# A change to a kernel

A Trainium2 kernel in raw Bass. Each change is traced through the code before it is run; then its result is given, and at the end why.

## The inputs

From the reference program:

~~~python
D_MODEL = 1024
BATCH = 1
SEQ = 256
DEPTH = 1
CHUNK = 64
HG_HEADS = 8
HG_DK = 64
HG_DV = 64
HG_WIDTH = HG_HEADS * HG_DK
CONV_WIDTH = 512
CONV_K = 3
N_BRANCH = 2
PEER_HEADS = 8
PEER_NKEYS = 128
PEER_N = PEER_NKEYS * PEER_NKEYS
PEER_QDIM = 256
PEER_HALF = PEER_QDIM // 2
PEER_TOPK = 16
PEER_BLOCK = 128
EPS = 1e-6
IN_SPLITS = [HG_WIDTH] * 4 + [CONV_WIDTH] * 3 + [N_BRANCH * D_MODEL]
IN_COLS = sum(IN_SPLITS)
DEPTH_2 = 2
HEAD_DIM = 64
SB_HEADS = 8
SB_WIDTH = SB_HEADS * HEAD_DIM
POOL_WINDOWS = (2, 4, 8, 16)
POOL_WIDTH = D_MODEL // 2
POOL_GROUP = POOL_WIDTH // len(POOL_WINDOWS)
EVEN_IN = 3 * SB_WIDTH + POOL_WIDTH
EVEN_MIX = SB_WIDTH + POOL_WIDTH
MOBA_HEADS = D_MODEL // HEAD_DIM
MOBA_WIDTH = MOBA_HEADS * HEAD_DIM
MOBA_BLOCK = 256
MOBA_TOPK = 3
MOBA_QCHUNK = 16
Q_BLOCK = 128
D_FF = 2816
N_EVEN = (DEPTH_2 + 1) // 2
N_ODD = DEPTH_2 // 2
RMS_EPS = 1e-6
_drawn_inputs = setup_inputs
def setup_inputs(seed=0):
    out = dict(first_inputs(seed))
    for name, value in second_inputs(seed + 1).items():
        if name != "x":
            out[name + "_2"] = value
    return out
def setup_inputs(seed=0):
    import zlib
    import numpy as np
    out = dict(_drawn_inputs(seed))
    spreads = {}
    factors = {'hg_lb_logits': 3.942, 'hg_out_norm_g': 3.575, 'norm_ffn_g': 2.842}
    for name, (base, spread) in spreads.items():
        noise = np.random.default_rng([zlib.crc32(name.encode()), seed]).standard_normal(out[name].shape)
        drawn = base * np.exp(spread * noise) if base else spread * noise
        out[name] = __import__('jax').numpy.asarray(drawn.astype(out[name].dtype))
    for name, factor in factors.items():
        out[name] = (out[name] * factor).astype(out[name].dtype)
    return out
~~~

## The kernel

This version passes the check below. Parts that the changes do not touch are left out, as marked.

~~~python
from contextlib import ExitStack
import numpy as np
import concourse.bass as bass
from concourse import mybir
from concourse.alu_op_type import AluOpType as ALU
STOP = None
ACT = mybir.ActivationFunctionType
AX_X = mybir.AxisListType.X
F32 = mybir.dt.float32
F32R = mybir.dt.float32r
U32 = mybir.dt.uint32
BF16 = mybir.dt.bfloat16
P = 128
T = 256
D = 1024
KT = D // P
TT = T // P
# ... lines 18 to 20 left out
NKEYS = 128
# ... lines 22 to 25 left out
D_FF = 2816
FT = D_FF // P
# ... lines 28 to 30 left out
RING = 4
# ... lines 32 to 39 left out
ENDS = {"mix": "w_out", "peer": "peer", "ffn0": "ffn0", "even": "even_out", "ffn1": "ffn1",
# ... lines 41 to 81 left out
SHUFFLED = {"even_in": 16, "qkv": 16}
EARLY, U_BUFFERS = 20, 4
EARLY_IN_CHOICE = 10
EARLY_AT = {7: 0, 10: 1, 12: 2, 15: 3}
EARLY_AT_END = 3
GATES_AT = 10
LOOP_STEPS = NKEYS - EARLY
# ... lines 89 to 91 left out
RAW, W_HI, W_LO = 0, RING * D, 2 * RING * D
H_HI = 3 * RING * D
H_LO = H_HI + KT * T
MID = H_LO + KT * T
COLS = MID + 5 * 2 * T
ONES = COLS + P
RSTD = ONES + 2 * P
# ... lines 99 to 109 left out
def stream_plan():
    names = [n for n, _ in STREAM]
    end = names.index(ENDS[STOP or "all"]) + 1
    first, at = {}, 0
    for name, n in STREAM[:end]:
        first[name] = at
# ... lines 116 to 119 left out
def ring_plan():
    first, at = stream_plan()
    if "peer" not in first:
        return first, at
    after = first["peer"] + 2 * NKEYS
# ... lines 125 to 136 left out
def build(nc, stream, x_in, cols_in, ones_in, keys_in, wpool_in, mixc_in, attc_in, out):
    first, NSLAB = ring_plan()
# ... lines 139 to 142 left out
    at = 0
    for name, n in (("w_in", 44), ("branch", 8), ("w_out", 8), ("wquery", 16), ("even_in", 16),
                    ("pooled", 4), ("even_out", 8), ("qkv", 24), ("w_o", 8)):
        if name in first or name == "pooled" and "even_in" in first:
            tile_at[name] = at
            at += n
    def source(n):
        if 8 <= n < 16:
            return n + 4 if n < MIX_V else n - 4
        i = n - first.get("qkv", NSLAB)
        if 0 <= i < V_SLABS:
            return n - i + 8 * (i % 2) + i // 2 + EARLY
        i = n - first.get("even_in", NSLAB)
        if 0 <= i < POOL_SLABS:
# ... lines 157 to 162 stand in the diff
            return first["peer"] + min(2 * (n - first["peer"] - LOOP_STEPS) + 2, 2 * NKEYS - 1)
        return n
    def second_slab(s):
# ... lines 166 to 173 stand in the diff
                return borrowed[j - tile_at[name]]
        return tile[:, 2 * (j % 2) + half, :]
    def pair_buf(c, tt):
        return tile[:, 2 * (c // 2 % 2) + tt, :]
    def reads(engine, j):
        return sum(r == engine for r in readers[:j + 1])
    with ExitStack() as ctx:
        def sb(name, at, shape, dt=F32):
            return nc.alloc_sbuf_tensor_at(name, [P] + shape, dt, offset=BASE + 4 * at)
        def sem(name):
            return ctx.enter_context(nc.semaphore(name))
        raw = sb("raw", RAW, [RING, D])
        w_hi = sb("w_hi", W_HI, [RING, D], F32R)
        w_lo = sb("w_lo", W_LO, [RING, D], F32R)
# ... lines 188 to 190 left out
        scaled = sb("scaled", MID, [2, 2 * T])
        hid = sb("hid", MID + 4 * T, [2, T])
# ... lines 193 to 196 left out
        ones, iota = lane[:, 0, :], lane[:, 1, :]
        rstd = sb("rstd", RSTD, [T])
# ... lines 199 to 211 left out
        A = ARENA + 6656
# ... lines 213 to 231 left out
        S = sb("S", A + 19520, [4, 4, P])
# ... lines 233 to 236 left out
        X = sb("X", ARENA + 2560, [2, 4, T])
        osq = sb("osq", ARENA + 4608, [4, T])
        final_rms = sb("final_rms", EYE + P, [TT])
        final_diag = sb("final_diag", A + 9232, [TT, P])
# ... lines 241 to 283 left out
        asp = sb("asp", A + 7232, [HEADS, 3 * P])
        win = sb("win", ARENA + 2560, [2, PAD + T])
        pooled = sb("pooled", ARENA + 4608, [4, T])
        bq = sb("bq", A, [KT, T])
        bk = sb("bk", A + 2048, [KT, T])
# ... lines 289 to 294 stand in the diff
        front = ctx.enter_context(nc.psum_tensor("front", [P, 2, 2 * T], F32))
# ... lines 296 to 301 stand in the diff
        lo_ready = sem("slab_lo_ready")
        slab_used = sem("slab_used")
        pool_done = sem("pool_products_done")
        tile_read = {"act": sem("tile_read_by_act"), "dve": sem("tile_read_by_dve")}
        x_landed = [sem(f"x_half{i}_landed") for i in range(2)]
# ... lines 307 to 322 left out
        token_diag_ready = sem("token_norm_diagonal_ready")
        token_spread = sem("token_norm_spread_over_features")
# ... lines 325 to 328 left out
        bank_done = sem("output_bank_done")
# ... lines 330 to 335 left out
        scaled_ready = sem("front_scaled")
        lows_out = sem("front_low_products_copied")
        parts_added = sem("front_parts_added")
        last_front = sem("last_expert_slab_of_loop_done")
        h32_ready = sem("norm_h32")
        nh_hi = sem("norm_h_hi")
        nh_lo = sem("norm_h_lo")
        gate_ready = sem("gate_ready")
        first_gates = sem("first_gate_scaled")
# ... lines 345 to 350 stand in the diff
        gained_by_act = sem("x_of_last_pairs_times_gain")
        forget_ready = sem("forget_ready")
        q_ready = sem("mixer_queries_scaled")
        logf_ready = sem("logf_ready")
        lb_diff = sem("lb_diff")
# ... lines 356 to 444 left out
        SUM_AT = {"mlp": tile[:, 0, :], "project": front[:, 0, 0:T]}
# ... lines 446 to 459 left out
        def _(sp):
# ... lines 461 to 469 left out
            def load(n):
                sp.wait_ge(slab_used if n < RING + PLAIN else lo_ready, n + 1 - RING)
                sp.dma_start(raw[:, n % RING, :], stream[source(n), :, :]).then_inc(landed[n % RING], 16)
            def steady(a, b, shift=0):
                with sp.Fori(a // RING, b // RING) as turn:
                    for s in range(RING):
                        sp.wait_ge(lo_ready, turn * RING + (s + 1 - RING))
                        sp.dma_start(raw[:, s, :], stream[bass.ds(turn * RING + (s + shift), 1), :, :]
                                     .rearrange("a p n -> (a p) n")).then_inc(landed[s], 16)
            def load_early(j):
                if j >= U_BUFFERS:
                    sp.wait_ge(early_used, j + 1 - U_BUFFERS)
                of = first["peer"] + 2 * (LOOP_STEPS + j) - 1
                sp.dma_start(early_u[:, j % U_BUFFERS, :], stream[of, :, :]).then_inc(early_landed[j % U_BUFFERS], 16)
            def bring_back(s):
                if s >= LOOP_STEPS + 4:
                    sp.wait_ge(hid_ready, s - 3)
                sp.dma_start(early_buf(s), early_dram[s - LOOP_STEPS, :, :]).then_inc(early_back[s % 4], 16)
            def store_early(j):
                if j + U_BUFFERS < EARLY:
                    load_early(j + U_BUFFERS)
                sp.wait_ge(early_ready, j + 1)
                sp.dma_start(early_dram[j, :, :], early_out[:, j % 2, :]).then_inc(early_stored[j % 2], 16)
# ... lines 493 to 496 left out
            sp.wait_ge(slab_used, first["branch"] + 1)
# ... lines 498 to 507 left out
            sp.wait_ge(pick_used, T)
            at = seconds_alone // RING * RING
            steady(first["peer"] + RING, at)
            for n in range(at, seconds_alone):
                load(n)
            for half in early_stored:
                sp.wait_ge(half, 8 * EARLY)
            for s in range(LOOP_STEPS, LOOP_STEPS + 4):
                bring_back(s)
            for s in range(LOOP_STEPS - 1, NKEYS):
                load(second_slab(s))
# ... lines 519 to 536 stand in the diff
                             (h32 if STOP is None else x)[:, k:k + 2, :]).then_inc(out_done, 16)
            sp.wait_ge(out_done, 16 * (KT // 2))
        @block.gpsimd
        def _(pool):
            for q in range(1, N_NORMS):
                if q == 2:
                    for n in range(first["wquery"] + RING, first["peer"] + RING):
                        pool.wait_ge(lo_ready, n)
                        pool.wait_ge(hi_ready, n + 1)
                        nc.gpsimd.tensor_tensor(w_lo[:, n % RING, :], raw[:, n % RING, :],
                                                w_hi[:, n % RING, :].bitcast(F32),
                                                ALU.subtract).then_inc(lo_ready, 1)
# ... lines 549 to 562 left out
        def _(act):
            own = [0]
            def link(ins):
                ins.then_inc(act_own, 1)
                own[0] += 1
                act.wait_ge(act_own, own[0])
            def split_hi(n, turn=None, per=0):
                if turn is None and n >= NSLAB:
                    return
                s = n % RING
                loads = n // RING + 1
                if turn is None:
                    act.wait_ge(landed[s], 16 * loads)
                    if n >= RING:
                        act.wait_ge(slab_used, n + 1 - RING)
                else:
                    act.wait_ge(landed[s], turn * (16 * per // RING) + 16 * loads)
                    act.wait_ge(slab_used, turn * per + (n + 1 - RING))
                nc.scalar.copy(w_hi[:, s, :], raw[:, s, :]).then_inc(hi_ready, 1)
# ... lines 582 to 611 left out
            def mlp(func, n0, steps, fronts_, done, after_first=None, split_two=True):
# ... lines 613 to 642 left out
                def last_step(s, n):
                    k = s % 2
                    act.wait_ge(slab_used, n + 1)
                    nc.scalar.copy(scaled[:, k, 0:T], fronts[:, 0, T:2 * T]).then_inc(lows_out, 1)
                    act.wait_ge(scaled_ready, done + s + 1)
                    nc.scalar.activation(scaled[:, k, 0:T], scaled[:, k, 0:T], func).then_inc(gate_ready, 1)
                    split_hi(n + RING)
                    act.wait_ge(hid_ready, done + s + 1)
                    nc.scalar.copy(mid_hi[:, k, :], hid[:, k, :]).then_inc(mid_hi_ready, 1)
                    split_hi(n + 1 + RING)
                    split_hi(n + 2 + RING)
                def first_step(n):
# ... lines 655 to 657 left out
                    act.wait_ge(first_gates, (done - NKEYS) // FT + 1)
                    nc.scalar.activation(scaled[:, k, 0:T], scaled[:, k, 0:T], func).then_inc(gate_ready, 1)
                    act.wait_ge(hid_ready, done + 1)
                    nc.scalar.copy(mid_hi[:, k, :], hid[:, k, :]).then_inc(mid_hi_ready, 1)
# ... lines 662 to 670 left out
                turns = 4 if fronts_ == 2 else 2
# ... lines 672 to 677 left out
                loops = (steps - begin - (1 if fronts_ == 2 else 2)) // turns
                with act.Fori(0, loops) as turn:
                    for c in range(turns):
                        step(begin + c, m + c * per_step, turn, turns)
                        split_hi(m + c * per_step + fronts_ + RING, turn, turns * per_step)
                for s in range(begin + loops * turns, steps):
                    m = n + (s - 1) * per_step
                    if fronts_ == 2 and s == steps - 1:
                        last_step(s, m)
                        continue
# ... lines 688 to 693 stand in the diff
            for half in range(2):
                act.wait_ge(x_landed[half], 16)
                for k in (4 * half, 4 * half + 1):
                    g = COL["norm_mix_g"] + k
                    nc.scalar.activation(h0[:, k, :], x[:, k, :], ACT.Copy, scale=cols[:, g:g + 1])\
                        .then_inc(h0_by["act"], 1)
                if half == 0:
# ... lines 701 to 704 left out
            for k in range(0, KT, 2):
                act.wait_ge(h32_ready, k // 2 + 1)
                nc.scalar.copy(h_hi[:, k:k + 2, :], h32[:, k:k + 2, :]).then_inc(nh_hi, 2)
# ... lines 708 to 710 left out
            for i in range(44):
# ... lines 712 to 725 left out
                else:
                    act.wait_ge(slab_used, n + i + 1)
# ... lines 728 to 762 left out
            if "peer" in first:
# ... lines 764 to 797 left out
                def gate_rows(t, b):
                    for c in range(1, 4):
                        to = pick_rows(b, 0)[:, c, :]
# ... lines 801 to 836 left out
            def turn_x():
                eps = cols[:, COL["eps"]:COL["eps"] + 1]
                nc.scalar.activation(token_rms[:, 0:1], eps, ACT.Sqrt)
                for tt in range(TT):
                    act.wait_ge(bank_done, 2 * tt + 1)
                    nc.scalar.copy(x_tokens[:, tt, 0:D // 2], banks[:, 2 * tt, :]).then_inc(x_tokens_by_act, 1)
# ... lines 843 to 856 left out
            done = NKEYS
            attc_loaded = False
            for kind, i in layer_stages():
# ... lines 860 to 866 left out
                else:
# ... lines 868 to 870 left out
                    split_hi(late)
                    if kind == "ffn":
                        split_hi(first[f"ffn{i}"] + RING)
                        split_hi(first[f"ffn{i}"] + 1 + RING)
                    root(q)
                if not attc_loaded:
                    attc_loaded = True
                    nc.scalar.dma_start(attc[:, :], attc_in).then_inc(attc_sem, 16)
# ... lines 879 to 885 stand in the diff
                    def ln_one_plus(g, steps):
                        of = slice(4 * g, 4 * g + 4)
                        for step in steps:
                            if step == 0:
                                act.wait_ge(z_read, 4 * g + 4)
                                link(nc.scalar.activation(asp[:, of, :], az[:, of, :], ACT.Abs))
                            elif step == 1:
                                link(nc.scalar.activation(asp[:, of, :], asp[:, of, :], ACT.Exp, scale=-1.0))
# ... lines 894 to 901 left out
                    for i in range(16):
                        if i == EVEN_V:
                            stick_exp(0)
                        act.wait_ge(slab_used, n + i + 1)
# ... lines 906 to 926 left out
                    for a in (4, 6):
                        act.wait_ge(tile_read["dve"], reads("dve", tile_at["pooled"] + a - 3))
                        nc.scalar.copy(y_hi[:, a:a + 2, :], y32[:, a:a + 2, :]).then_inc(y_hi_ready, 1)
# ... lines 930 to 1011 left out
        def _(dve):
            own = [0]
            def link(ins):
                ins.then_inc(dve_own, 1)
                own[0] += 1
                dve.wait_ge(dve_own, own[0])
            def split_lo(n, turn=None, per=0):
                if turn is None and n >= NSLAB:
                    return
                s = n % RING
                dve.wait_ge(hi_ready, n + 1 if turn is None else turn * per + (n + 1))
                nc.vector.tensor_tensor(w_lo[:, s, :], raw[:, s, :], w_hi[:, s, :].bitcast(F32),
                                        ALU.subtract).then_inc(lo_ready, 1)
            def col(name, i=0):
                return cols[:, COL[name] + i:COL[name] + i + 1]
            def add_squares(q):
                to = sq
# ... lines 1029 to 1047 left out
            def r_columns(count):
                dve.wait_ge(r_turned, count)
                to = banks[:, 3, 0:T:P] if count == 1 else front[:, 1, 0:T:P]
# ... lines 1051 to 1070 left out
            def mlp(n0, steps, fronts_, done, after_first=None, split_two=True):
                per_step = fronts_ + 1
                def step(s, n, turn=None, turns=0):
# ... lines 1074 to 1082 left out
                    if fronts_ == 2:
                        r = r.unsqueeze(1).broadcast_to([P, 2, T])
                        to = scaled[:, k, :].rearrange("p (a t) -> p a t", a=2)
# ... lines 1086 to 1137 left out
                def first_step(n):
                    k = 0
                    dve.wait_ge(slab_used, n + 2)
                    nc.vector.tensor_tensor(scaled[:, k, 0:T], fronts[:, k, 0:T], rstd[:, :], ALU.mult)\
                        .then_inc(first_gates, 1)
                    nc.vector.tensor_tensor(scaled[:, k, T:2 * T], fronts[:, k, T:2 * T], rstd[:, :], ALU.mult)\
                        .then_inc(scaled_ready, 1)
                    dve.wait_ge(scaled_ready, done + 1)
                    dve.wait_ge(gate_ready, done + 1)
                    nc.vector.tensor_tensor(hid[:, k, :], scaled[:, k, 0:T], scaled[:, k, T:2 * T], ALU.mult)\
                        .then_inc(hid_ready, 1)
                    if split_two:
                        split_lo(n + RING)
                    dve.wait_ge(mid_hi_ready, done + 1)
                    nc.vector.tensor_tensor(mid_lo[:, k, :], hid[:, k, :], mid_hi[:, k, :].bitcast(F32),
                                            ALU.subtract).then_inc(mid_lo_ready, 1)
# ... lines 1154 to 1162 left out
                turns = 4 if fronts_ == 2 else 2
# ... lines 1164 to 1169 left out
                loops = (steps - begin - (1 if fronts_ == 2 else 2)) // turns
                with dve.Fori(0, loops) as turn:
                    for c in range(turns):
                        step(begin + c, m + c * per_step, turn, turns)
                        split_lo(m + c * per_step + fronts_ + RING, turn, turns * per_step)
                for s in range(begin + loops * turns, steps):
                    m = n + (s - 1) * per_step
                    if fronts_ == 2 and s == steps - 1:
                        last_step(s, m)
                        continue
# ... lines 1180 to 1185 stand in the diff
                nc.vector.tensor_tensor(x[:, m, :], tile_buf(j), x[:, m, :], ALU.add)\
                    .then_inc(tile_read["dve"], 1)
            dve.sem_inc(lo_ready, PLAIN)
            dve.wait_ge(cols_landed, 16)
            for half in range(2):
                dve.wait_ge(x_landed[half], 16)
                for k in (4 * half + 2, 4 * half + 3):
                    nc.vector.tensor_scalar(h0[:, k, :], x[:, k, :], col("norm_mix_g", k), None, ALU.mult)\
                        .then_inc(h0_by["dve"], 1)
            link(nc.vector.tensor_tensor(lbw[:, 0, :], cols[:, COL["lb0"]:COL["lb0"] + 4],
# ... lines 1196 to 1198 left out
            nc.vector.tensor_tensor(lbw[:, 2, :], cols[:, COL["lb1"]:COL["lb1"] + 4], lbw[:, 0, :],
                                    ALU.subtract).then_inc(lb_diff, 1)
# ... lines 1201 to 1203 left out
            def h_low(k):
                dve.wait_ge(nh_hi, k + 2)
                nc.vector.tensor_tensor(h_lo[:, k:k + 2, :], h32[:, k:k + 2, :],
                                        h_hi[:, k:k + 2, :].bitcast(F32), ALU.subtract).then_inc(nh_lo, 2)
# ... lines 1208 to 1229 left out
            def level_prepare(l):
                m = seq[l]
                to = X[:, l % 2, :, :]
# ... lines 1233 to 1262 left out
            def level_operands(l):
                m = seq[l]
                dve.wait_ge(level_exp, l + 1)
                to = X[:, l % 2, :, :]
# ... lines 1267 to 1384 left out
            if "peer" in first:
# ... lines 1386 to 1520 left out
                for s in range(LOOP_STEPS, NKEYS):
                    dve.wait_ge(mid_hi_ready, s + 1)
                    nc.vector.tensor_tensor(mid_lo[:, s % 2, :], hid[:, s % 2, :], mid_hi[:, s % 2, :].bitcast(F32),
                                            ALU.subtract).then_inc(mid_lo_ready, 1)
# ... lines 1525 to 1529 left out
                dve.sem_inc(scaled_ready, EARLY)
                for tt in range(TT):
                    dve.wait_ge(bank_done, 2 * tt + 2)
# ... lines 1533 to 1547 left out
            done = NKEYS
            q = 2
            ys = 2
            banks_done = 4
            stages = list(layer_stages())
            def scale_residual():
                dve.wait_ge(token_spread, 1)
                for k in range(0, KT, 2):
                    ins = nc.vector.tensor_tensor(x[:, k:k + 2, :], x[:, k:k + 2, :],
                                                  tile[:, 2, :].unsqueeze(1).broadcast_to([P, 2, T]), ALU.mult)
                link(ins)
            for at, (kind, i) in enumerate(stages):
                inverse_rms(q, late, *([first[f"ffn{i}"] + RING + f for f in range(2)]
                                       if kind == "ffn" else []))
                q += 1
                if kind == "ffn":
                    if q == 3:
                        dve.wait_ge(token_roots, 1)
                        link(nc.vector.reciprocal(token_rms[:, :], token_rms[:, :]))
# ... lines 1567 to 1579 stand in the diff
                    if at + 1 < len(stages):
                        operand_lo(q, stage_gain(*stages[at + 1]))
                    banks_done += 4
                elif kind == "even":
                    dve.wait_ge(attc_sem, 32)
# ... lines 1585 to 1588 left out
                    def stick_L_of(g):
                        a, b = 4 * g, 4 * g + 4
                        dve.wait_ge(ln_ready, g + 1)
                        nc.vector.scalar_tensor_tensor(asp[:, a:b, :], az[:, a:b, :], 0.0, asp[:, a:b, :],
                                                       ALU.max, ALU.add).then_inc(stick_L, 1)
                    def stick_logs(g):
                        for h in range(4 * g, 4 * g + 4):
                            dve.wait_ge(later_done, h + 1)
                            nc.vector.tensor_tensor(az[:, h, :], banks[:, h % 4, 0:3 * P], az[:, h, :],
                                                    ALU.add).then_inc(stick_w, 1)
                    def window_means(g):
# ... lines 1600 to 1604 left out
                        for r in range(g + 1):
                            to = win[:, r % 2, :]
# ... lines 1607 to 1611 left out
                        nc.vector.tensor_tensor(pooled[:, g, :], src[:, PAD:], pu[:, g, PAD:],
                                                ALU.subtract).then_inc(pooled_ready, 1)
# ... lines 1614 to 1734 left out
            else:
                dve.sem_inc(result_ready, 4)
        @block.tensor
        def _(pe):
            def mm(out, lhsT, rhs, start, stop, **kw):
                return nc.tensor.matmul(out, lhsT, rhs, start=start, stop=stop, **kw)
            def wait_slab(n, turn=None, per=0):
                pe.wait_ge(lo_ready, n + 1 if turn is None else turn * per + (n + 1))
            def three(out, s, c, r_hi, r_lo, start, stop, **kw):
                hi, lo = w_hi[:, s, c:c + P], w_lo[:, s, c:c + P]
                mm(out, hi, r_hi, start, False, **kw)
                mm(out, hi, r_lo, False, False, **kw)
                return mm(out, lo, r_hi, False, stop, **kw)
            def free_tile(j):
# ... lines 1749 to 1753 left out
                    if name in first and 2 <= j - tile_at[name] < 4:
                        return
                    if name in first and 4 <= j - tile_at[name] < 6:
                        before = 4
# ... lines 1758 to 1767 stand in the diff
                return ins
            def project(name, i, n, hi, lo, lows=None, ks=range(KT), parts={}, sum_of=None):
                j = tile_at[name] + i
                free_tile(j)
                wait_slab(n)
                for k in ks:
                    if lows is not None:
# ... lines 1775 to 1783 left out
                ins.then_inc(slab_used, 1)
            def first_two(outs, n, q_, together):
                wait_slab(n + 1)
                for k in range(KT):
                    pe.wait_ge(nh_hi, 8 * q_ + k + 1)
                    for f, out in enumerate(outs):
                        s, c = (n + f) % RING, k * P
                        mm(out, w_hi[:, s, c:c + P], h_hi[:, k, :], k == 0 and not (f and together), False,
                           skip_group_check=True)
                        mm(out, w_lo[:, s, c:c + P], h_hi[:, k, :], False, False, skip_group_check=True)
                for f, out in enumerate(outs):
                    for k in range(KT):
                        if f == 0:
                            pe.wait_ge(nh_lo, 8 * q_ + k + 1)
                        ins = mm(out, w_hi[:, (n + f) % RING, k * P:(k + 1) * P], h_lo[:, k, :], False,
                                 k == KT - 1, skip_group_check=True)
                    ins.then_inc(slab_used, 1)
# ... lines 1801 to 1819 left out
            def norm(q):
                pe.wait_ge(sq_summed, q + 1)
                if q == 2:
                    mm(sum_at[q], ones, sq[:, 0, :], True, False, skip_group_check=True)
                    for tt in range(TT):
                        pe.wait_ge(eps_diag_ready, tt + 1)
                        ins = mm(sum_at[q][:, tt * P:(tt + 1) * P], ones, eps_diag[:, tt, :], False, tt == TT - 1,
                                 skip_group_check=True)
                    ins.then_inc(sums, 1)
                    return
                mm(sum_at[q], ones, sq[:, 0, :], True, True).then_inc(sums, 1)
            def turn_rstd(q):
# ... lines 1832 to 1834 left out
                to = banks[:, 3, :] if q < 2 else front[:, 1, :]
# ... lines 1836 to 1839 left out
            def mlp(n0, steps, fronts_, done, seeded, banks_done, q=None, more=0, late_sum=False):
# ... lines 1841 to 1850 left out
                def feed(s, n, turn=None, turns=0, sum_of=None, counted=True):
                    S0 = done + s
                    whole = fronts_ == 1 or s >= 2
                    if s >= 2 or turn is not None:
                        wait(turn, turns, scaled_ready, S0 - 1 if fronts_ == 1 else S0)
                    if q is not None and s == 0:
                        first_two([fronts[:, 0, f * T:(f + 1) * T] for f in range(2)], n, q, True)
                        return
                    for f in range(1 if late_sum and s == 2 else 0, fronts_):
                        wait_slab(n + f, turn, turns * per_step)
                        at = f if whole and fronts_ == 2 else s % 2
                        alone = f == 1 and s == steps - 1 and turn is None
                        if whole and not alone:
                            ins = wide(fronts[:, at, :], (n + f) % RING)
                        for k in range(0 if whole and not alone else KT):
                            ins = three(fronts[:, at, f * T:(f + 1) * T], (n + f) % RING, k * P,
                                        h_hi[:, k, :], h_lo[:, k, :], k == 0, k == KT - 1)
                            if sum_of is not None and f == 0 and k == 2:
                                norm(sum_of)
                        if counted:
                            ins.then_inc(slab_used, 1)
                        elif s == steps - 1:
                            ins.then_inc(last_front, 1)
                def drain(s, n, turn=None, turns=0, last=False, used=1):
                    S0 = done + s
                    wait(turn, turns, mid_lo_ready, S0 + 1)
                    wait_slab(n, turn, turns * per_step)
                    begin = s == 0 and not seeded and turn is None
                    for b in range(4 if seeded else 0):
                        a, c = [part[:, s % 2, b // 2 * P:(b // 2 + 1) * P] for part in (mid_hi, mid_lo)]
                        hi, lo = [part[:, n % RING, b % 2 * D // 2:(b % 2 + 1) * D // 2] for part in (w_hi, w_lo)]
                        mm(banks[:, b, :], a, hi, False, False, skip_group_check=True)
                        mm(banks[:, b, :], c, hi, False, False, skip_group_check=True)
                        ins = mm(banks[:, b, :], a, lo, False, False, skip_group_check=True)
                        if last:
                            ins.then_inc(bank_done, 1)
                    for m in range(0 if seeded else KT):
                        ins = three(acc[:, m, :], n % RING, m * P, mid_hi[:, s % 2, :], mid_lo[:, s % 2, :],
                                    begin and m % 2 == 0, False, skip_group_check=True)
                        if last and m % 2:
                            ins.then_inc(bank_done, 1)
                    if not last:
                        ins.then_inc(slab_used, used)
                    else:
                        pe.wait_ge(bank_done, banks_done + 4)
                        pe.sem_inc(slab_used, 1)
                feed(0, n0)
                n = n0 + fronts_
                turns = 4 if fronts_ == 2 else 2
# ... lines 1900 to 1904 left out
                if q == 2:
                    for tt in range(TT):
                        pe.wait_ge(token_diag_ready, tt + 1)
                        ins = mm(tile[:, 2, tt * P:(tt + 1) * P], ones, final_diag[:, tt, :], True, True)
                    ins.then_inc(token_spread, 1)
# ... lines 1910 to 1913 left out
                drain(0, n + fronts_, used=2 if late_sum or fronts_ == 1 else 1)
                n += per_step
                begin = 3
                if fronts_ == 1:
                    drain(1, n + fronts_)
                else:
                    feed(2, n)
                    drain(1, n + fronts_)
                m = n + (begin - 2) * per_step
                loops = (steps - begin - (1 if fronts_ == 2 else 2)) // turns
                with pe.Fori(0, loops) as turn:
                    for c in range(turns):
                        feed(begin + c, m + c * per_step, turn, turns)
                        drain(begin - 1 + c, m + c * per_step + fronts_, turn, turns)
                for s in range(begin + loops * turns, steps - (fronts_ == 1)):
                    m = n + (s - 2) * per_step
                    feed(s, m)
                    if fronts_ == 1 and s == steps - 2:
                        feed(s + 1, m + per_step, counted=False)
                    drain(s - 1, m + fronts_, used=2 if fronts_ == 1 and s == steps - 2 else 1)
                if fronts_ == 1:
# ... lines 1935 to 1940 stand in the diff
            def level_scores(l):
                if l >= 0:
                    pe.wait_ge(level_ready, l + 1)
                else:
# ... lines 1945 to 1971 left out
            for i in range(44):
                if i in (MIX_V, MIX_V + 2):
                    project_tokens("w_in", i, i - MIX_V, n + i, h_hi, h_lo)
                elif i < PLAIN:
                    free_tile(i)
                    pe.wait_ge(landed[i], 16)
# ... lines 1978 to 2020 left out
            if "peer" in first:
# ... lines 2022 to 2072 left out
                done = len(EARLY_AT) + EARLY_AT_END
# ... lines 2074 to 2097 left out
                def weights(b, c, k):
# ... lines 2099 to 2102 left out
                    mm(o, pick_rows(b, 0)[:, k, :], pick_rows(b, 1)[:, k, :], True, True).then_inc(pick_used, 1)
# ... lines 2104 to 2132 left out
                            ins.then_inc(x_turned, 1)
            done = NKEYS
            q = 2
            ys = 2
            for kind, i in layer_stages():
# ... lines 2138 to 2144 stand in the diff
                        pe.wait_ge(stick_L, g + 1)
                        for h in range(4 * g, 4 * g + 4):
                            if g == 0:
                                pe.wait_ge(z_read, 8)
                            else:
                                pe.wait_ge(stick_w, h - 3)
                            o = banks[:, h % 4, 0:3 * P]
                            mm(o, from_here, asp[:, h, :], True, True)
                            mm(o[:, P:2 * P], minus_ones, asp[:, h, 2 * P:3 * P], False, True,
                               skip_group_check=True).then_inc(later_done, 1)
                    def head_scores(pair):
# ... lines 2156 to 2158 left out
                        for part in range(2):
                            for h in (2 * pair, 2 * pair + 1):
# ... lines 2161 to 2165 left out
                                else:
                                    mm(banks[:, h % 4, T:T + P], k_[:, P:T], q_[:, P:T], False, False,
                                       skip_group_check=True)
                        if pair == 0:
                            pe.wait_ge(masks_16, 1)
                        for h in (2 * pair, 2 * pair + 1):
                            for at in (0, T):
                                ins = mm(banks[:, h % 4, at:at + P], eye_16[:, :], not_past_16[:, :], False, at == T,
                                         skip_group_check=True)
# ... lines 2175 to 2288 left out
def slabs(inputs):
# ... lines 2290 to 2300 left out
    def ffn(pre, layer):
        g = tiles(inputs[f"{pre}_gate_2"][layer])
        up = tiles(inputs[f"{pre}_up_2"][layer])
        down = inputs[f"{pre}_down_2"][layer].reshape(FT, P, D)
        body = np.stack([g[1:], up[1:], down[:-1]], 1).reshape(3 * (FT - 1), P, D)
        return [g[0:1], up[0:1], body, down[-1:]]
# ... lines 2307 to 2347 left out
~~~

## The check

Each version is built for the chip and then run in the instruction-level simulator with its race detector on. The run must end, and the outputs must be finite and agree with the reference within bounds. A version can fail by a data race, a semaphore race, a deadlock, NaN or inf, wrong values, a read of memory that it has not written, or a refusal by the build. The simulator fills memory that was never written with NaN and refuses most reads of bytes that still belong to an earlier tile. The race detector takes semaphore waits and drains, with what follows from them, as order. Queue order serves between TensorE's matmuls and transposes, except in the row-tile case below; on another engine it does not order a compute instruction's write after an earlier compute instruction's read, whatever the distance. It also counts as data races, when nothing orders them, two engines on one PSUM bank and 32-partition quadrant, reads included; two matmuls from different row tiles of one tiling mode into one bank and quadrant; and two Pool instructions in which different Q7 cores both read or both write the same 16 partitions, the cores being counted from each operand's start partition. A wait on an engine's compute instruction covers its earlier compute instructions. Most reads of SBUF or PSUM bytes last written under another tensor's name are refused, padding included.

## Change 1, to the kernel above

~~~diff
--- before.py
+++ after.py
@@ -157,6 +157,12 @@
             return n - i + 4 * (i % 2) + i // 2 + EARLY
         if POOL_SLABS <= i < 16:
             return n - i + (i + 4 if i < EVEN_V else i - 4) + EARLY
+        for f in range(4):
+            i = n - first.get(f"ffn{f}", NSLAB)
+            if 0 <= i < 2 * FT:
+                return n - i + (i if i < 2 else 3 * (i // 2) - 1 + i % 2) + EARLY
+            if 2 * FT <= i < 3 * FT:
+                return n - i + min(3 * (i - 2 * FT) + 4, 3 * FT - 1) + EARLY
         if n >= after_peer:
             return n + EARLY
         if n >= seconds_alone:
@@ -166,8 +172,8 @@
         return first["peer"] + LOOP_STEPS + s
     def slab_of(name, i):
         return first[name] + i
-    def wides(done):
-        return LOOP_STEPS + (done - NKEYS) // FT * (FT - 2)
+    def lows_before(i):
+        return LOOP_STEPS + i * (FT - 1)
     def tile_buf(j, half=0):
         for name in ("even_in", "qkv"):
             if name in first and 2 <= j - tile_at[name] < 4:
@@ -289,6 +295,7 @@
         bv = sb("bv", A + 4096, [TT, D])
         sc = sb("sc", A + 6144, [4, 3 * P])
         st = sb("st", A + 7680, [3, 4, 2])
+        mid_all = sb("mid_all", A, [FT, 2, T], F32R)
         pT = sb("pT", A + 17472, [ODD_HEADS, 3 * P])
         assert A + 17472 + ODD_HEADS * 3 * P <= X_AT
         acc = ctx.enter_context(nc.psum_tensor("acc", [P, KT, T], F32))
@@ -296,6 +303,19 @@
         tile = ctx.enter_context(nc.psum_tensor("tile", [P, 4, T], F32))
         banks = acc[:, :, :].rearrange("p (b a) t -> p b (a t)", b=4)
         fronts = front[:, :, :]
+        def step_banks(s):
+            return banks[:, 2:4, :] if s % 2 else banks[:, 0:2, :]
+        def out_pair(i, b, half):
+            at = slice(half * T, (half + 1) * T)
+            if b < 2:
+                return tile[:, half:4:2, :] if b == (i == 1) else front[:, :, at]
+            return banks[:, 2 * b - 4:2 * b - 2, at]
+        def out_bank(i, m):
+            b, j = m // 2, m % 2
+            if b < 2:
+                return (tile[:, 2 * j:2 * j + 2, :].rearrange("p a t -> p (a t)") if b == (i == 1)
+                        else front[:, j, :])
+            return banks[:, 2 * b - 4 + j, :]
         borrowed = {i: banks[:, i, 0:T] for i in (2, 3)}
         landed = [sem(f"slab_landed{i}") for i in range(RING)]
         hi_ready = sem("slab_hi_ready")
@@ -345,6 +365,8 @@
         hid_ready = sem("hid_ready")
         mid_hi_ready = sem("mid_hi_ready")
         mid_lo_ready = sem("mid_lo_ready")
+        lows_final = sem("second_matrix_low_halves_done")
+        lows_added = sem("second_matrix_low_halves_added")
         out_done = sem("out_done")
         final_diag_ready = sem("final_norm_diagonal_ready")
         final_spread = sem("final_norm_spread_over_features")
@@ -519,18 +541,25 @@
                 if s - 1 >= LOOP_STEPS + 4:
                     bring_back(s - 1)
             bring_back(NKEYS - 1)
+            def pattern(n, turns, at, steps, stride):
+                with sp.Fori(0, turns) as turn:
+                    for c in range(RING):
+                        sp.wait_ge(lo_ready, turn * RING + (n + c + 1 - RING))
+                        sp.dma_start(raw[:, (n + c) % RING, :],
+                                     stream[bass.ds(turn * stride + (at + EARLY + steps[c]), 1), :, :]
+                                     .rearrange("a p n -> (a p) n")).then_inc(landed[(n + c) % RING], 16)
             at = after_peer
-            for name in [x for x in SHUFFLED if x in first] + [None]:
-                end = NSLAB if name is None else first[name]
-                for n in range(at, min(-(-at // RING) * RING, end)):
+            for f in range(4):
+                n0 = first[f"ffn{f}"]
+                for n in range(at, n0 + 2):
                     load(n)
-                at = -(-at // RING) * RING
-                steady(at, end // RING * RING, EARLY)
-                at = end // RING * RING
-                stop = NSLAB if name is None else -(-(end + SHUFFLED[name]) // RING) * RING
-                for n in range(at, stop):
+                pattern(n0 + 2, (FT - 2) // 2, n0 + 2, (0, 1, 3, 4), 6)
+                for n in range(n0 + 2 * FT - 2, n0 + 2 * FT):
                     load(n)
-                at = stop
+                pattern(n0 + 2 * FT, (FT - 2) // 4, n0 + 4, (0, 3, 6, 9), 12)
+                at = n0 + 3 * FT - 2
+            for n in range(at, NSLAB):
+                load(n)
             for k in range(0, KT, 2):
                 sp.wait_ge(result_ready, k // 2 + 1)
                 sp.dma_start(out[:, k:k + 2, :],
@@ -688,6 +717,29 @@
                     step(s, m)
                     if fronts_ == 2 or s != steps - 2:
                         split_hi(m + fronts_ + RING)
+            def ffn(i, done):
+                def gate(s):
+                    k = s % 2
+                    nc.scalar.activation(scaled[:, k, 0:T], scaled[:, k, 0:T], ACT.Silu).then_inc(gate_ready, 1)
+                def mid(s):
+                    act.wait_ge(hid_ready, done + s + 1)
+                    nc.scalar.copy(mid_all[:, s, 0, :], hid[:, s % 2, :]).then_inc(mid_hi_ready, 1)
+                n0 = first[f"ffn{i}"]
+                act.wait_ge(first_gates, i + 1)
+                gate(0)
+                mid(0)
+                for s in range(1, FT):
+                    n = n0 + 2 * s
+                    split_hi(n + RING)
+                    act.wait_ge(slab_used, n + 2)
+                    nc.scalar.copy(scaled[:, s % 2, :].rearrange("p (a t) -> p a t", a=2),
+                                   step_banks(s)[:, :, T:2 * T]).then_inc(lows_out, 1)
+                    act.wait_ge(scaled_ready, done + s + 1)
+                    gate(s)
+                    split_hi(n + 1 + RING)
+                    mid(s)
+                for s in range(FT - 1):
+                    split_hi(n0 + 2 * FT + s + RING)
             act.sem_inc(hi_ready, PLAIN)
             act.wait_ge(cols_landed, 16)
             nc.scalar.activation(rstd[:, 0:1], cols[:, COL["eps"]:COL["eps"] + 1], ACT.Sqrt)
@@ -879,7 +931,7 @@
                     nc.scalar.dma_start(wpool[:, :, :], wpool_in).then_inc(attc_sem, 16)
                 q += 1
                 if kind == "ffn":
-                    mlp(ACT.Silu, first[f"ffn{i}"], FT, 2, done, split_two=False)
+                    ffn(i, done)
                     done += FT
                     late = first[f"ffn{i}"] + 3 * FT - 1 + RING
                 elif kind == "even":
@@ -1180,6 +1232,51 @@
                     step(s, m)
                     if fronts_ == 2 or s != steps - 2:
                         split_lo(m + fronts_ + RING)
+            def ffn(i, done, after_first):
+                def hidden(s):
+                    k = s % 2
+                    dve.wait_ge(gate_ready, done + s + 1)
+                    nc.vector.tensor_tensor(hid[:, k, :], scaled[:, k, 0:T], scaled[:, k, T:2 * T], ALU.mult)\
+                        .then_inc(hid_ready, 1)
+                def mid(s):
+                    dve.wait_ge(mid_hi_ready, done + s + 1)
+                    nc.vector.tensor_tensor(mid_all[:, s, 1, :], hid[:, s % 2, :], mid_all[:, s, 0, :].bitcast(F32),
+                                            ALU.subtract).then_inc(mid_lo_ready, 1)
+                n0 = first[f"ffn{i}"]
+                dve.wait_ge(slab_used, n0 + 2)
+                nc.vector.tensor_tensor(scaled[:, 0, 0:T], fronts[:, 0, 0:T], rstd[:, :], ALU.mult)\
+                    .then_inc(first_gates, 1)
+                nc.vector.tensor_tensor(scaled[:, 0, T:2 * T], fronts[:, 0, T:2 * T], rstd[:, :], ALU.mult)\
+                    .then_inc(scaled_ready, 1)
+                dve.wait_ge(scaled_ready, done + 1)
+                hidden(0)
+                mid(0)
+                if after_first:
+                    after_first()
+                r = rstd[:, :].unsqueeze(1).broadcast_to([P, 2, T])
+                for s in range(1, FT):
+                    n = n0 + 2 * s
+                    to = scaled[:, s % 2, :].rearrange("p (a t) -> p a t", a=2)
+                    dve.wait_ge(slab_used, n + 2)
+                    dve.wait_ge(lows_out, lows_before(i) + s)
+                    nc.vector.tensor_tensor(to, step_banks(s)[:, :, 0:T], to, ALU.add).then_inc(parts_added, 1)
+                    dve.wait_ge(parts_added, lows_before(i) + s)
+                    nc.vector.tensor_tensor(to, to, r, ALU.mult).then_inc(scaled_ready, 1)
+                    split_lo(n + RING)
+                    hidden(s)
+                    split_lo(n + 1 + RING)
+                    mid(s)
+                for s in range(FT - 3):
+                    split_lo(n0 + 2 * FT + s + RING)
+                for b in range(4):
+                    if b < 3:
+                        dve.wait_ge(lows_final, 3 * i + b + 1)
+                    else:
+                        dve.wait_ge(slab_used, n0 + 3 * FT - 1)
+                    nc.vector.scalar_tensor_tensor(x[:, 2 * b:2 * b + 2, :], out_pair(i, b, 1), 0.5,
+                                                   x[:, 2 * b:2 * b + 2, :], ALU.mult, ALU.add)                        .then_inc(lows_added, 1)
+                    if b == 0:
+                        split_lo(n0 + 3 * FT - 3 + RING)
             def add_tile(name, m):
                 j = tile_at[name] + m
                 dve.wait_ge(slab_used, slab_of(name, m) + 1)
@@ -1567,13 +1664,14 @@
                         for tt in range(TT):
                             nc.vector.tensor_scalar(final_diag[:, tt, :], eye[:, :], token_rms[:, tt:tt + 1], None,
                                                     ALU.mult).then_inc(token_diag_ready, 1)
-                    mlp(first[f"ffn{i}"], FT, 2, done, scale_residual if q == 3 else None, False)
+                    ffn(i, done, scale_residual if q == 3 else None)
                     done += FT
                     late = first[f"ffn{i}"] + 3 * FT - 1 + RING
                     for b in range(4):
                         dve.wait_ge(bank_done, banks_done + b + 1)
+                        dve.wait_ge(lows_added, 4 * i + b + 1)
                         nc.vector.scalar_tensor_tensor(x[:, 2 * b:2 * b + 2, :],
-                                                       acc[:, 2 * b:2 * b + 2, :], 0.5,
+                                                       out_pair(i, b, 0), 0.5,
                                                        x[:, 2 * b:2 * b + 2, :], ALU.mult, ALU.add)\
                             .then_inc(x_ready, 1)
                     split_lo(first[f"ffn{i}"] + 3 * FT - 2 + RING)
@@ -1758,10 +1856,12 @@
                 if j >= before:
                     r = readers[j - before]
                     pe.wait_ge(tile_read[r], reads(r, j - before))
-            def wide(bank, slot):
+            def wide(bank, slot, sum_of=None):
                 for k in range(KT):
                     mm(bank, w_hi[:, slot, k * P:(k + 1) * P], h_parts[:, :, k, :], k == 0, False,
                        skip_group_check=True)
+                    if sum_of is not None and k == 3:
+                        norm(sum_of)
                 for k in range(KT):
                     ins = mm(bank[:, 0:T], w_lo[:, slot, k * P:(k + 1) * P], h_hi[:, k, :], False, k == KT - 1,
                              skip_group_check=True)
@@ -1935,6 +2035,66 @@
                     drain(steps - 2, n + (steps - 3) * per_step + fronts_)
                 for s in range(steps - 1, steps + more):
                     drain(s, n0 + steps * per_step - 1 + (s - steps + 1), last=s == steps + more - 1)
+            def ffn(i, done, q, banks_done):
+                n0 = first[f"ffn{i}"]
+                def feed(s, n, turn=None, sum_of=None):
+                    if turn is not None:
+                        pe.wait_ge(scaled_ready, turn * 2 + (done + s - 1))
+                    elif s >= 3:
+                        pe.wait_ge(scaled_ready, done + s - 1)
+                    for f in range(2):
+                        wait_slab(n + f, turn, 4)
+                        wide(step_banks(s)[:, f, :], (n + f) % RING, None if f else sum_of).then_inc(slab_used, 1)
+                def drain(s):
+                    n = n0 + 2 * FT + s
+                    pe.wait_ge(mid_lo_ready, done + s + 1)
+                    wait_slab(n)
+                    if s == 0:
+                        groups = [range(0, 6), range(6, KT)]
+                    elif s == FT - 2:
+                        groups = [range(m, m + 2) for m in range(0, KT, 2)]
+                    else:
+                        groups = [range(KT)]
+                    for ms in groups:
+                        for m in ms:
+                            if s == 0 and m in (4, 6):
+                                pe.wait_ge(parts_added, lows_before(i) + FT + m // 2 - 4)
+                            ins = mm(out_bank(i, m), w_hi[:, n % RING, m * P:(m + 1) * P], mid_all[:, s, :, :],
+                                     s == 0, False, skip_group_check=True)
+                        for m in ms:
+                            ins = mm(out_bank(i, m)[:, 0:T], w_lo[:, n % RING, m * P:(m + 1) * P],
+                                     mid_all[:, s, 0, :], False, False, skip_group_check=True)
+                        if s == FT - 2 and ms[-1] < KT - 1:
+                            ins.then_inc(lows_final, 1)
+                    ins.then_inc(slab_used, 1)
+                def last_drain(s):
+                    n = n0 + 2 * FT + s
+                    pe.wait_ge(mid_lo_ready, done + s + 1)
+                    wait_slab(n)
+                    for m in range(KT):
+                        if m % 2 == 0:
+                            pe.wait_ge(lows_added, 4 * i + m // 2 + 1)
+                        ins = three(out_bank(i, m)[:, 0:T], n % RING, m * P, mid_all[:, s, 0, :], mid_all[:, s, 1, :],
+                                    False, False, skip_group_check=True)
+                        if m % 2:
+                            ins.then_inc(bank_done, 1)
+                    pe.wait_ge(bank_done, banks_done + 4)
+                    pe.sem_inc(slab_used, 1)
+                first_two([fronts[:, 0, f * T:(f + 1) * T] for f in range(2)], n0, q, True)
+                feed(1, n0 + 2, sum_of=q)
+                if q == 2:
+                    for tt in range(TT):
+                        pe.wait_ge(token_diag_ready, tt + 1)
+                        ins = mm(tile[:, 2, tt * P:(tt + 1) * P], ones, final_diag[:, tt, :], True, True)
+                    ins.then_inc(token_spread, 1)
+                feed(2, n0 + 4)
+                with pe.Fori(0, (FT - 4) // 2) as turn:
+                    for c in range(2):
+                        feed(3 + c, n0 + 6 + 2 * c, turn)
+                feed(FT - 1, n0 + 2 * FT - 2)
+                for s in range(FT - 1):
+                    drain(s)
+                last_drain(FT - 1)
             def head(ap, h, tt):
                 p = DH * (h % 2)
                 return ap[p:p + DH, h // 2, tt * P:(tt + 1) * P]
@@ -2138,7 +2298,7 @@
                 lows = 8 * q
                 q += 1
                 if kind == "ffn":
-                    mlp(first[f"ffn{i}"], FT, 2, done, False, 4 * (i + 1), q - 1, late_sum=True)
+                    ffn(i, done, q - 1, 4 * (i + 1))
                     done += FT
                 elif kind == "even":
                     def later_sums(g):
~~~

### Trace

1. The diff, hunk by hunk.
 - `source(n)`: new map for the 66 slabs of each ffn.
 - `wides` becomes `lows_before`, the base for `lows_out` and `parts_added`.
 - `mid_all` [22,2,T] F32R at A, 11264 words.
 - `step_banks`, `out_pair` and `out_bank`: views of acc, tile and front.
 - Semaphores `lows_final` and `lows_added`.
 - SP: `pattern` loops replace `steady` after the peer stage.
 - ACT, DVE and PE each get `ffn`, used in place of `mlp`. `wide` gains `sum_of`.
 - DVE's result adds read `out_pair(i, b, 0)` after `lows_added`.

2. Slab map. The host order is g0, up0, then (g, up, down of s-1), then down 21. For i=2,3,4,5 the map gives 2,3,5,6; i=43 gives 63-1+1=63, which is up 21. Down j gives 3j+4: j=0 is 4, j=20 is 64, and j=21 gives `min(67, 65)`=65. All are correct. `pattern(n0+2, 10, ...)` covers n0+2 to n0+41 with offsets 0,1,3,4 and stride 6; trip 9 ends at n0+60, which the map also gives for i=41 (60-1+1). Two loads follow. The second pattern covers n0+44 to n0+63 from stream n0+4, step 3, stride 12. The remaining n0+64 and n0+65 go through `load`. Each raw slot waits for `lo_ready` of n-3, as `load` does.

3. Splits. Are any skipped or out of order? Before `ffn`, ACT has issued n0+3 (`late`), n0+4 and n0+5. Steps 1 to 21 issue n0+6 to n0+47; the closing loop of 21 issues n0+48 to n0+68. The next `late` is n0+69. DVE: n0+6 to n0+47, then 19 slabs to n0+66, then n0+67 at b==0, then n0+68 by the existing line. The two sequences agree without a gap.

4. `slab_used`. `first_two` reaches n0+2, feed(s) reaches n0+2s+2, and drain(s) reaches n0+45+s, so drain(20) gives n0+65, exactly what DVE waits for at b==3. The last `sem_inc` gives n0+66. PE's loop has nine trips with s=3 to 20, and feed(21) follows. With n moving by 4 per trip, slots and bank parity stay fixed.

5. Feed banks. Step 1 uses banks 2,3 of acc and step 2 uses 0,1. Can feed(3) overwrite step 1's banks early? It waits `scaled_ready` done+2, posted after step 1's add read the high half and after DVE waited `lows_out` for ACT's read of the low half. In the loop, `turn * 2 + (done + s - 1)` keeps that distance. ACT and DVE never read one bank together, since DVE's add waits `lows_out` at `lows_before(i) + s`, with 21 increments per ffn.

6. Same-engine hazard on `hid`: hidden(s) overwrites what mid(s-2) read on DVE, and PE's wait for `mid_lo_ready` no longer stands between the feeds. Does anything order it? Hidden(s) waits `gate_ready` done+s+1; ACT posted that after waiting `scaled_ready` done+s+1, from a DVE multiply later than mid(s-2). The order holds, also against ACT's copy, which mid(s-2) waited for. ACT's low copy into `scaled[s%2]` follows its wait for `hid_ready` of s-2. The in-place add and multiply are separated by `parts_added`; at s=0 `dve.wait_ge(scaled_ready, done + 1)` stands before hidden(0).

7. The norm sum. It now sits inside slab n0+2's `wide`, at k==3, into tile for an mlp stage per `SUM_AT`, while `wide` accumulates in bank 2 of acc. A start flag clears its own bank only, as the Trainium skill's PSUM page says. Could it deadlock? It needs `sq_summed`; n0+3 is demanded only afterwards, and splits n0+4 and n0+5 need only `first_two`. The token spread into `tile[:, 2, :]` follows, and `scale_residual` reads it before DVE's step 1, so feed(3)'s wait covers that read before any drain writes tile.

8. Drain 0. For i=0, m=0,1 go to tile, 2,3 to front, 4,5 to banks 0,1 and 6,7 to banks 2,3: one full bank per m. Tile and front reads ended long before. At m==4 the wait is LB+22+2-4 = LB+20, step 20's read of banks 0,1. At m==6 it is LB+21, step 21's read of banks 2,3. `start` is true only at s==0, per whole bank; the w_lo product adds into the first half afterwards. The sum of both halves has all three products.

9. Ending. Drain 20 posts `lows_final` after pairs 0,1,2, three per ffn, matching `3 * i + b + 1`. DVE reads a pair's two banks while PE writes other pairs. `last_drain` waits `lows_added` for pair b before touching it, then writes only the first half, so the low half already added is not lost. The second x add waits both `bank_done` and `lows_added`, closing its read-after-write. PE's wait for pair 1 depends on DVE's n0+67 split, whose high half needs drain(19), already done, so there is no cycle.

10. Into the next stage. After ffn0 a projection may write tile as soon as h of features 0,1 exists; pair 0 was the one in tile and was read to make that x. After ffn1, `first_two` writes front first; `b == (i == 1)` puts pair 0 into front there. Banks 2,3 are written by the next feed(1) only after all eight `nh_hi` counts, hence after every x update.

11. Space. `mid_all` ends at A+11264 and covers `final_diag` (A+9232 to 9488), which is entry 18. That entry is written after feed(2), behind PE's token spread in queue order and through `slab_used`. bq, bk, bv, sc and asp belong to attention stages. `attc` and `wpool` are loaded by ACT before the first ffn and their addresses are left out; likewise where the turned x of the peer stage stood in PSUM when feed(1) takes banks 2,3. Neither shows a fault in print.

12. Legality. The 512-column moving operand [P,2,T] into a [P,512] bank is the shape `wide` already uses. Each DVE add has one PSUM input, writes SBUF in fp32, and ACT reads PSUM only. Each `mid_all[:, s]` half is written under that name before PE's `mid_lo_ready` wait releases the read.

13. Weighing. No printed line fails. The riskiest new access is DVE's read of low halves beside PE's last drain; `pe.wait_ge(lows_added, 4 * i + m // 2 + 1)` closes it. The remaining doubt is a left-out tenant of A to A+11264, or a late reader of acc before the first ffn. The forecast is a pass.

Verdict before the run: it passes the check (chance of passing: 77 in 100).

### Result

The version passed the check.

## Why change 1 passed

A near version failed with a data race:

~~~text
PsumBankConflict: PSUM bank conflict (core 0): DVE READ(tile) and the earlier PE WRITE(tile) both use PSUM bank 6, partitions 0-31, and nothing orders them: the earlier instruction is PE instruction #6800 and engine DVE is only synchronized with PE instructions through #6789.
Prior Instruction I-11938 :  PE Matmult out=[dt.float32@tile_set:[[1024, 128], [1, 256]]] in=[dt.float32r@mid_all_137_set+10752:[[11264, 128], [1, 256]], dt.float32r@w_lo_51_set+1024:[[4096, 128], [1, 128]]] start_tensor_calc=False stop_tensor_calc=False tile_size=(128, 128) tile_position=(0, 0) 
[cut]
~~~

From that version to this one (the hunks that bear on the fault; one other is left out):

~~~diff
--- before.py
+++ after.py
@@ -367,4 +367,5 @@
         mid_lo_ready = sem("mid_lo_ready")
         lows_final = sem("second_matrix_low_halves_done")
+        lows_added = sem("second_matrix_low_halves_added")
         out_done = sem("out_done")
         final_diag_ready = sem("final_norm_diagonal_ready")
@@ -1266,11 +1267,15 @@
                     split_lo(n + 1 + RING)
                     mid(s)
-                for s in range(FT - 2):
+                for s in range(FT - 3):
                     split_lo(n0 + 2 * FT + s + RING)
-                dve.wait_ge(lows_final, i + 1)
                 for b in range(4):
-                    ins = nc.vector.scalar_tensor_tensor(x[:, 2 * b:2 * b + 2, :], out_pair(i, b, 1), 0.5,
-                                                         x[:, 2 * b:2 * b + 2, :], ALU.mult, ALU.add)
-                link(ins)
+                    if b < 3:
+                        dve.wait_ge(lows_final, 3 * i + b + 1)
+                    else:
+                        dve.wait_ge(slab_used, n0 + 3 * FT - 1)
+                    nc.vector.scalar_tensor_tensor(x[:, 2 * b:2 * b + 2, :], out_pair(i, b, 1), 0.5,
+                                                   x[:, 2 * b:2 * b + 2, :], ALU.mult, ALU.add)                        .then_inc(lows_added, 1)
+                    if b == 0:
+                        split_lo(n0 + 3 * FT - 3 + RING)
             def add_tile(name, m):
                 j = tile_at[name] + m
@@ -2044,5 +2050,11 @@
                     pe.wait_ge(mid_lo_ready, done + s + 1)
                     wait_slab(n)
-                    for ms in (range(0, 6), range(6, KT)) if s == 0 else (range(KT),):
+                    if s == 0:
+                        groups = [range(0, 6), range(6, KT)]
+                    elif s == FT - 2:
+                        groups = [range(m, m + 2) for m in range(0, KT, 2)]
+                    else:
+                        groups = [range(KT)]
+                    for ms in groups:
                         for m in ms:
                             if s == 0 and m in (4, 6):
@@ -2050,9 +2062,9 @@
                             ins = mm(out_bank(i, m), w_hi[:, n % RING, m * P:(m + 1) * P], mid_all[:, s, :, :],
                                      s == 0, False, skip_group_check=True)
-                        if s == FT - 2:
-                            ins.then_inc(lows_final, 1)
                         for m in ms:
                             ins = mm(out_bank(i, m)[:, 0:T], w_lo[:, n % RING, m * P:(m + 1) * P],
                                      mid_all[:, s, 0, :], False, False, skip_group_check=True)
+                        if s == FT - 2 and ms[-1] < KT - 1:
+                            ins.then_inc(lows_final, 1)
                     ins.then_inc(slab_used, 1)
                 def last_drain(s):
@@ -2061,4 +2073,6 @@
                     wait_slab(n)
                     for m in range(KT):
+                        if m % 2 == 0:
+                            pe.wait_ge(lows_added, 4 * i + m // 2 + 1)
                         ins = three(out_bank(i, m)[:, 0:T], n % RING, m * P, mid_all[:, s, 0, :], mid_all[:, s, 1, :],
                                     False, False, skip_group_check=True)
~~~

The most delicate point is the end of each ffn. DVE reads the low halves with `out_pair(i, b, 1)` while PE still has `last_drain` to write into the same banks. In the near version, `lows_final` was posted after the eight wide matmuls of drain 20, and `last_drain` waited for no DVE read.

Its message fits exactly. `mid_all` offset 10752 is 21 × 512, the last drain. The output at the start of `tile` is m=0, in an ffn other than i=1; the printed message does not say which. From #6789, eight `w_lo` matmuls and the three of `three` reach #6800. The DVE reader is likely the low-half add of pair 0. The columns differ, but the check counts one PSUM bank and 32-partition quadrant as a conflict, and the PSUM page gives the same rule for trn2.

Here `lows_final` follows a pair's `w_lo` matmuls in drain 20, and `slab_used` at n0+65 serves pair 3. DVE therefore starts after PE has left the pair. `pe.wait_ge(lows_added, 4 * i + m // 2 + 1)` then keeps `last_drain` off it until the read is complete.

The added wait makes no cycle. The `split_lo` of n0+67 after pair 0 needs ACT's split, which needs `slab_used` n0+64, posted by drain 19. The chip is not run.

The trace in hindsight. The forecast was right. Steps 9 and 13 decided it: they name the low-half reads beside the last drain, and the `lows_added` wait that the near version lacks. Step 12 is false in "ACT reads PSUM only": `gate` reads `scaled` and `mid` reads `hid`, both in SBUF; only the copy from `step_banks(s)` reads PSUM. This does not touch the outcome. The recounts of slabs, splits, `slab_used` and `parts_added` hold. Step 11 left open the tenants of A to A+11264 and the turned x in PSUM, and step 10 rested on a stage order not fully printed; the pass settles these for the simulator only.

To carry over. To carry over, for accesses that share a 32-partition quadrant: when one engine reads half of a PSUM bank between another engine's matmuls into it, check both edges: the signal must follow the last earlier write to that bank and quadrant, and the next write there must wait for the read, even where the columns are disjoint.
